# A change to a kernel

A Trainium2 kernel in Tile for eight cores. Each change is traced through the code before it is run; then its result is given, and at the end why.

## The inputs

From the reference program:

~~~python
D_MODEL = 1024
BATCH = 1
SEQ = 256
DEPTH = 1
EPS = 1e-5
NEG_INF = -1e30
A_HEADS = 8
A_HEAD_DIM = 64
A_WIDTH = A_HEADS * A_HEAD_DIM
A_PATTERNS = ((128, 1), (512, 4), (2048, 16))
A_QBLOCK = 64
B_HEADS = 8
B_NOPE = 64
B_ROPE = 32
B_V = 64
B_WIDTH = B_HEADS * B_V
Q_LORA = 256
KV_LORA = 128
ROPE_THETA = 10000.0
B_QBLOCK = 128
OFF_QA = 0
OFF_KA = OFF_QA + A_WIDTH
OFF_VA = OFF_KA + A_WIDTH
OFF_CQ = OFF_VA + A_WIDTH
OFF_CKV = OFF_CQ + Q_LORA
OFF_KR = OFF_CKV + KV_LORA
OFF_GA = OFF_KR + B_ROPE
OFF_GB = OFF_GA + D_MODEL
IN_COLS = OFF_GB + D_MODEL
N_EXPERTS = 32
TOP_K = 4
D_EXPERT = D_MODEL
SWIGLU_LIMIT = 7.0
SWIGLU_ALPHA = 1.702
MOE_BLOCK = 256
kernel_name = "hybrid_dilated_mla_moe_encoder"
_drawn_inputs = setup_float32
def setup_float32(seed: int = 0) -> dict:
    key = jax.random.key(0)
    ks = jax.random.split(key, 20)
    n = jax.random.normal
    f = jnp.float32
    return {
        "x": n(ks[0], (BATCH, SEQ, D_MODEL), f),
        "norm1_g": 1.0 + 0.02 * n(ks[1], (DEPTH, D_MODEL), f),
        "w_in": n(ks[2], (DEPTH, D_MODEL, IN_COLS), f) * D_MODEL ** -0.5,
        "q_a_norm_g": 1.0 + 0.02 * n(ks[3], (DEPTH, Q_LORA), f),
        "kv_a_norm_g": 1.0 + 0.02 * n(ks[4], (DEPTH, KV_LORA), f),
        "w_uq": n(ks[5], (DEPTH, Q_LORA, B_HEADS, B_NOPE + B_ROPE), f) * Q_LORA ** -0.5,
        "w_uk": n(ks[6], (DEPTH, KV_LORA, B_HEADS, B_NOPE), f) * KV_LORA ** -0.5,
        "w_uv": n(ks[7], (DEPTH, KV_LORA, B_HEADS, B_V), f) * KV_LORA ** -0.5,
        "w_a_out": n(ks[8], (DEPTH, A_WIDTH, D_MODEL), f) * A_WIDTH ** -0.5,
        "w_b_out": n(ks[9], (DEPTH, B_WIDTH, D_MODEL), f) * B_WIDTH ** -0.5,
        "w_o": n(ks[10], (DEPTH, D_MODEL, D_MODEL), f) * D_MODEL ** -0.5,
        "norm2_g": 1.0 + 0.02 * n(ks[11], (DEPTH, D_MODEL), f),
        "w_router": n(ks[12], (DEPTH, D_MODEL, N_EXPERTS), f) * D_MODEL ** -0.5,
        "b_router": 0.01 * n(ks[13], (DEPTH, N_EXPERTS), f),
        "w_gate_up": n(ks[14], (DEPTH, N_EXPERTS, D_MODEL, 2 * D_EXPERT), f) * D_MODEL ** -0.5,
        "b_gate_up": 0.02 * n(ks[15], (DEPTH, N_EXPERTS, 2 * D_EXPERT), f),
        "w_down": n(ks[16], (DEPTH, N_EXPERTS, D_EXPERT, D_MODEL), f) * D_EXPERT ** -0.5,
        "b_down": 0.02 * n(ks[17], (DEPTH, N_EXPERTS, D_MODEL), f),
        "final_g": 1.0 + 0.02 * n(ks[18], (D_MODEL,), f),
    }
def setup_float32(seed=0):
    import zlib
    import numpy as np
    out = dict(_drawn_inputs(seed))
    spreads = {}
    factors = {'q_a_norm_g': 8.0,
     'kv_a_norm_g': 5.21,
     'b_gate_up': 5.153,
     'b_down': 24.136,
     'final_g': 24.584,
     'norm2_g': 3.252,
     'b_router': 4.075}
    for name, (base, spread) in spreads.items():
        noise = np.random.default_rng([zlib.crc32(name.encode()), seed]).standard_normal(out[name].shape)
        drawn = base * np.exp(spread * noise) if base else spread * noise
        out[name] = __import__('jax').numpy.asarray(drawn.astype(out[name].dtype))
    for name, factor in factors.items():
        out[name] = (out[name] * factor).astype(out[name].dtype)
    return out
def setup_inputs():
    return {k: jnp.asarray(v).astype(jnp.bfloat16) for k, v in setup_float32(0).items()}
~~~

## The kernel

This version passes the check below. Parts that the changes do not touch are left out, as marked.

~~~python
import numpy as np
import ml_dtypes
import concourse.bass as bass
from concourse import mybir
BF = mybir.dt.bfloat16
F32 = mybir.dt.float32
ALU = mybir.AluOpType
ACTF = mybir.ActivationFunctionType
AX = mybir.AxisListType
G = [list(range(8))]
EPS = 1e-5
CAP = 64
NA = 12
NM = 4
NB = 2
HOLD = (6, 8, 10)
SPLIT = (5, 7, 4)
WARM = (4, 10, 10, 10)
FILL = (2, 5, 1, 0)
OFF_CQ, OFF_GA, OFF_GB = 1536, 1952, 2976
S8 = ("core_a", "core_b", "hbm")
def input_shard_spec():
    return {
        "w_uq": (None, None, S8, None),
        "w_uk": (None, None, S8, None),
        "w_uv": (None, None, S8, None),
        "w_a_out": (None, None, ("core_a", "core_b")),
        "w_b_out": (None, None, ("core_a", "core_b")),
        "w_o": (None, None, S8),
        "w_router": (None, S8, None),
        "w_gate_up": (None, S8, None, None),
        "b_gate_up": (None, S8, None),
        "w_down": (None, S8, None, None),
        "b_down": (None, S8, None),
    }
def _consts():
    core = np.zeros((8, 128, 16))
    for c in range(8):
        core[c, :, c] = 1
        core[c, :, 8] = -8.0 * 2.0 ** (-(c + 1.0))
    inv = 10000.0 ** (-np.arange(0, 32, 2, dtype=np.float64) / 32)
    ang = inv[:, None] * np.arange(256)[None, :]
    cs = np.concatenate([np.tile(np.cos(ang), (2, 1)), np.tile(np.sin(ang), (2, 1))], axis=1)
    return core.astype(np.float32), cs.astype(np.float32)
def kernel(tc, ins, outs):
# ... lines 46 to 49 left out
    cs_d = nc.inline_tensor(cs_np, name="cs_const")
    pid = nc.sync.partition_id()
    from contextlib import ExitStack
    st = ExitStack()
    with st:
        pool = st.enter_context(tc.sbuf_pool(name="keep", bufs=1))
        wpool = st.enter_context(tc.sbuf_pool(name="wts", bufs=NA))
        pp_ = tc.psum_pool(name="ps", bufs=8)
        psum = pp_.__enter__()
        fp = tc.sbuf_pool(name="front", bufs=1)
        front = fp.__enter__()
        ep = tc.sbuf_pool(name="early", bufs=1, side="right")
        early = ep.__enter__()
        def ps(shape, dt=F32, name="pst"):
            return psum.tile(shape, dt, name=name, tag="ps")
        x = ins["x"][0]
        w_in = ins["w_in"][0]
        xs = front.tile([128, 2, 1024], BF, name="xs", tag="xs")
        for t in range(2):
            nc.sync.dma_start(out=xs[:, t, :], in_=x[t * 128:(t + 1) * 128, :])
        vr = early.tile([19, 128], BF, name="vr")
        for o, n, v in ((0, 8, ins["norm1_g"][0]), (8, 8, ins["norm2_g"][0]), (16, 2, ins["q_a_norm_g"][0]), (18, 1, ins["kv_a_norm_g"][0])):
            nc.scalar.dma_start(out=vr[o:o + n, :], in_=v.rearrange("(k p) -> k p", p=128))
        identf = front.tile([128, 128], F32, name="identf")
        nc.gpsimd.memset(identf[:], 1.0)
        nc.gpsimd.affine_select(out=identf[:], in_=identf[:], compare_op=ALU.is_equal, fill=0.0, base=0, pattern=[[-1, 128]], channel_multiplier=1)
        identt = pool.tile([128, 128], BF, name="identt")
        nc.gpsimd.tensor_copy(identt[:], identf[:])
        ident = identt[:]
        dist = early.tile([128, 512], BF, name="dist", tag="dist")
        nc.gpsimd.iota(dist[:], pattern=[[128, 2], [-1, 256]], base=0, channel_multiplier=1, allow_small_or_imprecise_dtypes=True)
        colm = early.tile([128, 16], BF, name="colm")
        nc.gpsimd.iota(colm[:], pattern=[[1, 16]], base=0, channel_multiplier=0, allow_small_or_imprecise_dtypes=True)
        rowm = early.tile([128, 3], F32, name="rowm")
        rowi = early.tile([128, 3], mybir.dt.int32, name="rowi")
        nc.gpsimd.iota(rowi[:, 0:1], pattern=[[0, 1]], base=0, channel_multiplier=1)
        pidg = nc.gpsimd.partition_id()
        onesf = front.tile([128, 128], F32, name="onesf")
        mhalf = pool.tile([128, 4], F32, name="mhalf")
        wrm = pool.tile([128, 512], BF, name="wrm")
        wqk = early.tile([128, 8, 2, 96], BF, name="wqk")
        for j in range(2):
            nc.sync.dma_start(out=wqk[:, :, j, 0:64], in_=w_in[:, bass.ds(pid * 64 + 512 * j, 64)].rearrange("(k p) c -> p k c", p=128))
        wl = early.tile([128, 8, 416], BF, name="wl")
        nc.sync.dma_start(out=wl[:], in_=w_in[:, OFF_CQ:OFF_CQ + 416].rearrange("(k p) c -> p k c", p=128))
        core = pool.tile([128, 16], F32, name="core")
        nc.sync.dma_start(out=core[:], in_=core_d[bass.ds(pid, 1), :, :].rearrange("o p c -> (o p) c"))
        onehot = core[:, 0:8]
        csn = early.tile([128, 512], F32, name="csn")
        nc.sync.dma_start(out=csn[64:96, :], in_=cs_d[:, :])
        cmul_t = early.tile([128, 512], BF, name="cmul")
        abias_t = early.tile([128, 512], BF, name="abias")
        cmul = cmul_t[:].rearrange("p (t j) -> p t j", t=2)
        abias = abias_t[:].rearrange("p (t j) -> p t j", t=2)
        cw = pool.tile([128, 516], BF, name="cw")
        upper = cw[:, 0:128]
        ones = cw[:, 128:256]
        iota1 = cw[:, 256:256 + CAP]
        wide = cw[:, 320:516]
        pair = pool.tile([128, 128], F32, name="pair")
        wuq = early.tile([128, 2, 96], BF, name="wuq")
        nc.sync.dma_start(out=wuq[:], in_=ins["w_uq"][0].rearrange("(k p) h e -> p k (h e)", p=128))
        wuk = early.tile([128, 64], BF, name="wuk")
        nc.sync.dma_start(out=wuk[:], in_=ins["w_uk"][0].rearrange("p h e -> p (h e)"))
        wuv = early.tile([128, 64], BF, name="wuv")
        nc.sync.dma_start(out=wuv[:], in_=ins["w_uv"][0].rearrange("p h e -> p (h e)"))
        wv = early.tile([128, 8, 64], BF, name="wv")
        nc.sync.dma_start(out=wv[:], in_=w_in[:, bass.ds(pid * 64 + 1024, 64)].rearrange("(k p) c -> p k c", p=128))
        wg = front.tile([128, 8, 2, 256], BF, name="wg")
        for j, off in enumerate((OFF_GA, OFF_GB)):
            nc.sync.dma_start(out=wg[:, :, j, :], in_=w_in[:, bass.ds(pid // 2 * 256 + off, 256)].rearrange("(k p) c -> p k c", p=128))
        wao = front.tile([128, 8, 256], BF, name="wao")
        nc.sync.dma_start(out=wao[0:64], in_=ins["w_a_out"][0].rearrange("(h e) c -> e h c", e=64))
        nc.sync.dma_start(out=wao[64:128], in_=ins["w_b_out"][0].rearrange("(h e) c -> e h c", e=64))
        xc = front.tile([128, 2, 128], BF, name="xc")
        wo = front.tile([128, 4, 2, 128], BF, name="wo")
        nc.sync.dma_start(out=wo[:], in_=ins["w_o"][0].rearrange("(s p t) c -> p s t c", p=128, t=2))
        g2c = front.tile([128, 1], F32, name="g2c")
        wr = front.tile([128, 32], BF, name="wr")
        nc.gpsimd.dma_start(out=wr[:], in_=ins["w_router"][0])
        brt = front.tile([128, 32], BF, name="brt")
        nc.gpsimd.dma_start(out=brt[:], in_=ins["b_router"][0:1, :].to_broadcast([128, 32]))
        bgr = front.tile([64, 128], BF, name="bgr")
        nc.gpsimd.dma_start(out=bgr[:], in_=ins["b_gate_up"][0].rearrange("e (k p) -> (e k) p", p=128))
        bdn = pool.tile([128, 1024], BF, name="bdn")
        nc.vector.memset(bdn[:], 0.0)
        nc.gpsimd.dma_start(out=bdn[0:4], in_=ins["b_down"][0])
        fgr = front.tile([4, 256], BF, name="fgr")
        nc.gpsimd.dma_start(out=fgr[:], in_=ins["final_g"].rearrange("(q c) -> q c", q=4))
        prev = []
        chunks = {}
        def stream(wp, e, kind, idx, after=None):
            wt = wp.tile([128, 8, 512], BF, name="wt", tag="wt")
            if kind == "d":
                src = ins["w_down"][0, e, :, idx * 512:(idx + 1) * 512]
            else:
                off = (0 if kind == "g" else 1024) + idx * 512
                src = ins["w_gate_up"][0, e, :, off:off + 512]
            if (e, kind, idx) == (3, "d", 1):
                pieces = [(0, 8, 0, 256), (0, 4, 256, 512), (4, 6, 256, 512), (6, 8, 256, 512)]
            elif after is not None:
                n = SPLIT[len(hold) - 1]
                pieces = [(0, n, 0, 512), (n, 8, 0, 512)] if n else [(0, 8, 0, 512)]
            else:
                pieces = [(0, 8, 0, 512)]
            for q, (k0, k1, c0, c1_) in enumerate(pieces):
                d = nc.sync.dma_start(out=wt[:, k0:k1, c0:c1_], in_=src[k0 * 128:k1 * 128, c0:c1_].rearrange("(k p) f -> p k f", p=128))
                two = len(pieces) == 2
                if q == 0:
                    link(d, None if two else after)
                else:
                    link(d, after if two else None, two)
            chunks[(e, kind, idx)] = wt
        def link(d, after, throttle=True):
            if after is not None:
                tc.add_manual_dep(d.ins, after.ins.name, mybir.DependencyInfo(mybir.DependencyClass.Sync, mybir.DependencyReason.DATA), reason="exchange first")
            if throttle and len(prev) >= 2:
                tc.add_manual_dep(d.ins, prev[-2].ins.name, mybir.DependencyInfo(mybir.DependencyClass.Sync, mybir.DependencyReason.DATA), reason="stream depth")
            prev.append(d)
        order = [(e, k, i) for e in range(4) for (k, i) in (("g", 0), ("u", 0), ("g", 1), ("u", 1), ("d", 0), ("d", 1))]
        hold = {}
        for o in order[:HOLD[0]]:
            stream(wpool, *o)
        ET = mybir.EngineType
# ... lines 174 to 176 left out
        nc.vector.memset(onesf[:], 1.0)
        nc.vector.memset(mhalf[:], -0.5)
        m4 = early.tile([128, 2, 512], BF, name="m4", tag="pT")
        nc.vector.scalar_tensor_tensor(dist[:], dist[:], -1.0, dist[:], ALU.mult, ALU.max)
# ... lines 181 to 183 left out
        for i, m in enumerate((4, 16)):
            nc.vector.tensor_scalar(m4[:, i, 0:256].rearrange("p (a b) -> p a b", b=m), colm[:, 0:m].unsqueeze(1).to_broadcast([128, 256 // m, m]), rowm[:, i + 1:i + 2], None, ALU.is_equal)
        nc.vector.tensor_tensor(m4[:, 1, 0:256], m4[:, 0, 0:256], m4[:, 1, 0:256], ALU.add)
        nc.vector.scalar_tensor_tensor(cmul, dist[:].rearrange("p (t j) -> p t j", t=2), 64.0, m4[:, 1, 0:256].unsqueeze(1).to_broadcast([128, 2, 256]), ALU.is_le, ALU.add)
        nc.vector.tensor_scalar(m4[:, 0], cmul_t[:], 0.0, -8e30, ALU.is_equal, ALU.mult)
        pw = ps([128, 512], name="pw")
        def warm(n, src=None):
            for _ in range(n):
                l = wrm[:, 0:128] if src is None else src
                nc.tensor.matmul(pw[:], l, wrm[:], start=True, stop=True)
        warm(7)
        ssq = front.tile([128, 2], F32, name="ssq")
        xj = front.tile([128, 2, 1024], BF, name="xj", tag="mt")
        hT32 = early.tile([128, 8, 256], F32, name="hT32", tag="t8")
        hT = front.tile([128, 2, 8, 256], BF, name="hT")
        e1 = front.tile([128, 2], F32, name="e1")
        rs1 = front.tile([128, 2], F32, name="rs1")
        pvc = ps([128, 19], BF, name="pvc")
        nc.tensor.transpose(pvc[:], vr[:], ident[0:19, 0:19])
        vc = pool.tile([128, 19], F32, name="vc")
        nc.vector.tensor_copy(vc[:], pvc[:])
        g2 = vc[:, 8:16]
        g1b = vc[:, 0:8].unsqueeze(2).to_broadcast([128, 8, 128])
        tk = [slice(0, 128), slice(128, 256)]
        for t in range(2):
            nc.scalar.activation(xj[:, t, :], xs[:, t, :], ACTF.Square, accum_out=ssq[:, t:t + 1])
        for t in range(2):
            pt = ps([128, 8, 128], BF, name="pt")
            for k in range(8):
                nc.tensor.transpose(pt[:, k, :], xs[:, t, k * 128:(k + 1) * 128], ident)
            nc.vector.tensor_tensor(hT32[:, :, tk[t]], pt[:], g1b, ALU.mult)
            nc.scalar.copy(hT[:, 0, :, tk[t]], hT32[:, :, tk[t]])
        nc.gpsimd.tensor_copy(wqk[:, :, 0, 64:96], wl[:, :, 384:416])
        nc.gpsimd.tensor_scalar(wqk[:, :, 1, 64:80], wl[:, :, 400:416], -1.0, None, ALU.mult)
        nc.gpsimd.tensor_copy(wqk[:, :, 1, 80:96], wl[:, :, 384:400])
        warm(6)
        nc.vector.tensor_scalar(e1[:], ssq[:], 1.0 / 1024, EPS, ALU.mult, ALU.add)
        nc.gpsimd.tensor_tensor(rs1[:], e1[:], mhalf[:, 0:2], ALU.pow)
        for t in range(2):
            nc.vector.tensor_tensor(hT[:, 1, :, tk[t]], hT32[:, :, tk[t]], hT[:, 0, :, tk[t]], ALU.subtract)
        nc.vector.tensor_scalar(e1[:], e1[:], EPS, None, ALU.mult)
        grp = early.tile([128, 4, 2, 256], F32, name="grp", tag="t8")
        r1, r2, p0, p1 = (grp[:, i] for i in range(4))
        diag = early.tile([128, 2, 128], F32, name="diag", tag="diag")
        nc.vector.scalar_tensor_tensor(abias_t[:], dist[:], core[:, 8:9], m4[:, 0], ALU.mult, ALU.add)
        for t in range(2):
            nc.vector.tensor_scalar(diag[:, t, :], identf[:], rs1[:, t:t + 1], None, ALU.mult)
        nc.gpsimd.tensor_copy(g2c[:], vc[:, bass.ds(pidg + 8, 1)])
        nc.gpsimd.tensor_copy(xc[:], xs[:, :, bass.ds(pidg * 128, 128)])
        nc.gpsimd.memset(cw[:, 0:256], 1.0)
        nc.gpsimd.affine_select(out=upper, in_=upper, compare_op=ALU.is_ge, fill=0.0, base=0, pattern=[[1, 128]], channel_multiplier=-1)
        nc.gpsimd.iota(iota1, pattern=[[1, CAP]], base=1, channel_multiplier=0, allow_small_or_imprecise_dtypes=True)
        nc.gpsimd.memset(wide, 0.0)
        for b in range(8):
            nc.gpsimd.affine_select(out=wide[:, 67:128], in_=wide[:, 67:128], compare_op=ALU.not_equal, fill=1.0, base=-64 * b, pattern=[[-1, 61]], channel_multiplier=4)
        sel4 = front.tile([4, 32, 4], BF, name="sel4")
        nc.gpsimd.tensor_copy(sel4[:], ident[0:4, 0:4].unsqueeze(1).to_broadcast([4, 32, 4]))
        nc.gpsimd.memset(pair[:], 1.0)
        pv3 = pair[:].rearrange("p (a q) -> p a q", q=4)
        nc.gpsimd.affine_select(out=pv3, in_=pv3, compare_op=ALU.is_ge, fill=0.0, base=0, pattern=[[-4, 32], [0, 4]], channel_multiplier=1)
        nc.gpsimd.affine_select(out=pv3, in_=pv3, compare_op=ALU.is_ge, fill=0.0, base=3, pattern=[[4, 32], [0, 4]], channel_multiplier=-1)
        wuqs = early.tile([128, 2, 32], BF, name="wuqs")
        def proj(dst, lhs, vs=(0, 1)):
            for v in vs:
                for k in range(8):
                    nc.tensor.matmul(dst, lhs(k), hT[:, v, k, :], start=(v == 0 and k == 0), stop=(v == 1 and k == 7))
        def split(dst, src):
            nc.scalar.copy(dst[0], src)
            nc.vector.tensor_tensor(dst[1], src, dst[0], ALU.subtract)
        pa = [ps([96, 256], name=f"pa{j}") for j in range(2)]
        plat = [ps([128, 256], name=f"plat{m}") for m in range(3)]
# ... lines 255 to 257 left out
        pR = ps([128, 256], name="pR")
        nc.tensor.matmul(pR[:], onesf[:], diag[:].rearrange("p t j -> p (t j)"), start=True, stop=True)
        R1 = front.tile([128, 256], F32, name="R1")
        nc.scalar.copy(R1[:], pR[:])
        R1h = front.tile([128, 128], F32, name="R1h")
        R1b = R1h[:].unsqueeze(1).to_broadcast([128, 4, 128])
        cs1 = early.tile([128, 2, 256], F32, name="cs1")
# ... lines 265 to 268 left out
        qka = early.tile([64, 2, 256], F32, name="qka", tag="pT")
        for j in range(2):
            nc.vector.tensor_tensor(qka[:, j, :], pa[j][0:64], R1[0:64], ALU.mult)
        sq = early.tile([128, 3, 256], F32, name="sq")
        cnh = [early.tile([128, 3, 256], BF, name=f"cnh{v}") for v in range(2)]
        rsl = front.tile([128, 2, 2], F32, name="rsl")
        scq = front.tile([128, 2], F32, name="scq")
        R2 = early.tile([64, 256], F32, name="R2")
        qkb = early.tile([128, 2, 256], F32, name="qkb")
        def lat(m):
            proj(plat[m][:], lambda k: wl[:, k, m * 128:(m + 1) * 128])
        def late_evac(m):
            gv = vc[:, 16 + m:17 + m]
            nc.scalar.activation(cnh[0][:, m, :], plat[m][:], ACTF.Copy, scale=gv)
            nc.vector.scalar_tensor_tensor(cnh[1][:, m, :], plat[m][:], gv, cnh[0][:, m, :], ALU.mult, ALU.subtract)
            nc.scalar.activation(sq[:, m, :], plat[m][:], ACTF.Square)
        def rowstat(w, ms):
            pst = ps([128, 2], name=f"pstat{w}")
            for t in range(2):
                for m in ms:
                    nc.tensor.matmul(pst[:, t:t + 1], sq[:, m, tk[t]], onesf[:, 0:1], start=(m == ms[0]), stop=(m == ms[-1]))
            return pst
        def rowscale(w, pst, width):
            nc.vector.scalar_tensor_tensor(rsl[:, w, :], pst[:], 1.0 / width, e1[:], ALU.mult, ALU.add)
            nc.gpsimd.tensor_tensor(rsl[:, w, :], rsl[:, w, :], mhalf[:, 0:2], ALU.pow)
        lat(2)
        late_evac(2)
        nc.vector.tensor_tensor(r1[64:96, 1], pa[0][64:96], cs1[64:96, 0], ALU.mult)
        nc.vector.tensor_tensor(r2[64:96, 1], pa[1][64:96], cs1[64:96, 1], ALU.mult)
        nc.gpsimd.tensor_tensor(qkb[64:96, 1], r1[64:96, 1], r2[64:96, 1], ALU.add)
        sa = [ps([128, 256], name=f"sa{t}") for t in range(2)]
        for t in range(2):
            nc.tensor.matmul(sa[t][:], qka[:, 0, tk[t]], qka[:, 1, :], start=True, stop=False)
            nc.tensor.matmul(sa[t][:], ident, abias[:, t, :], start=False, stop=True)
        st1 = rowstat(1, (2,))
        nm0 = front.tile([128, 2], F32, name="nm0")
        l0 = front.tile([128, 2], F32, name="l0")
        for t in range(2):
            nc.vector.tensor_reduce(nm0[:, t:t + 1], sa[t][:], AX.X, ALU.max, negate=True)
            nc.vector.tensor_scalar(nm0[:, t:t + 1], nm0[:, t:t + 1], 0.125, None, ALU.mult)
            nc.scalar.activation(p0[:, t, :], sa[t][:], ACTF.Exp, bias=nm0[:, t:t + 1], scale=0.125)
        rowscale(1, st1, 128)
        half = bass.ds(pidg % 2 * 128, 128)
        nc.gpsimd.tensor_copy(R1h[:], R1[:, half])
        hTt = front.tile([128, 2, 8, 128], BF, name="hTt", tag="xs")
        nc.gpsimd.tensor_copy(hTt[:].rearrange("p v k n -> p (v k) n"), hT[:].rearrange("p v k n -> p (v k) n")[:, :, half])
        for t in range(2):
            nc.vector.scalar_tensor_tensor(p0[:, t, :], p0[:, t, :], 1.0, cmul[:, t, :], ALU.mult, ALU.mult, accum_out=l0[:, t:t + 1])
        lat(0)
        late_evac(0)
        diag2 = early.tile([128, 2, 128], F32, name="diag2", tag="diag")
        for t in range(2):
            nc.vector.tensor_scalar(diag2[:, t, :], identf[:], rsl[:, 1, t:t + 1], None, ALU.mult)
        nc.vector.reciprocal(l0[:], l0[:])
        for t in range(2):
            nc.vector.tensor_scalar(p0[:, t, :], p0[:, t, :], l0[:, t:t + 1], None, ALU.mult)
# ... lines 325 to 329 left out
        pR2 = ps([64, 256], name="pR2")
        nc.tensor.matmul(pR2[:], onesf[:, 0:64], diag2[:].rearrange("p t j -> p (t j)"), start=True, stop=True)
        nc.scalar.copy(R2[:], pR2[:])
        nc.vector.tensor_tensor(qkb[0:64, 1, :], pkn[:], R2[:], ALU.mult)
        po = ps([128, 256], name="po")
        def transp(which, p):
            pp = ps([128, 2, 256], F32, name="pp")
            pT = early.tile([128, 2, 256], F32, name=f"pT{which}", tag="pT")
            for t in range(2):
                for j in range(2):
                    nc.tensor.transpose(pp[:, j, tk[t]], p[:, t, j * 128:(j + 1) * 128], identf[:])
            nc.scalar.copy(pT[:], pp[:])
            return pT
        def weigh(which, pT):
            for j in range(2):
                nc.tensor.matmul(po[which * 64:which * 64 + 64, :], vab[:, which, j, :], pT[:, j, :], start=(j == 0), stop=(j == 1))
# ... lines 346 to 356 left out
        nc.vector.tensor_tensor(r1[64:96, 0], pqk[64:96], csv[:, 0], ALU.mult)
        nc.vector.tensor_tensor(qkb[64:96, 0], r1[64:96, 0], r2[64:96, 0], ALU.add)
        st0 = rowstat(0, (0, 1))
        rowscale(0, st0, 256)
        nc.vector.tensor_scalar(scq[:], rsl[:, 0, :], 96.0 ** -0.5, None, ALU.mult)
        sb = [ps([128, 256], name=f"sb{t}") for t in range(2)]
        for t in range(2):
            nc.tensor.matmul(sb[t][:], qkb[0:96, 0, tk[t]], qkb[0:96, 1, :], start=True, stop=True)
        pv = [ps([128, 2, 64], name=f"pv{w}") for w in range(2)]
        for t in range(2):
            for v in range(2):
                for k in range(8):
                    nc.tensor.matmul(pv[0][:, t, :], hT[:, v, k, tk[t]], wv[:, k, :], start=(v == 0 and k == 0), stop=(v == 1 and k == 7))
            for v in range(2):
                nc.tensor.matmul(pv[1][:, t, :], cnh[v][:, 2, tk[t]], wuv[:], start=(v == 0), stop=(v == 1))
        nm1 = front.tile([128, 2], F32, name="nm1")
        l1 = front.tile([128, 2], F32, name="l1")
        for t in range(2):
            nc.vector.tensor_reduce(nm1[:, t:t + 1], sb[t][:], AX.X, ALU.max, negate=True)
            nc.vector.tensor_tensor(nm1[:, t:t + 1], nm1[:, t:t + 1], scq[:, t:t + 1], ALU.mult)
            nc.scalar.activation(p1[:, t, :], sb[t][:], ACTF.Exp, bias=nm1[:, t:t + 1], scale=scq[:, t:t + 1], accum_out=l1[:, t:t + 1])
# ... lines 378 to 380 left out
        vab = early.tile([128, 2, 2, 64], F32, name="vab", tag="dist")
# ... lines 382 to 388 left out
        osb = front.tile([128, 2, 256], BF, name="osb")
# ... lines 390 to 392 left out
        o8 = front.tile([128, 8, 2, 128], BF, name="o8", tag="mt")
        for v in range(2):
            for t in range(2):
                dup = o8[:].rearrange("p (s t) v n -> p s t v n", t=2)[:, :, t, v, :]
                src = osb[:, v, tk[t]].unsqueeze(1).to_broadcast([128, 4, 128])
                hold["o"] = nc.vector.tensor_copy(dup, src) if v else nc.scalar.copy(dup, src)
        def gather(cc, i, dst, src):
            inc = cc.remote_dma_broadcast_einops(dst[:], src, remote_sem=cc.sems[i], repeat="R p f -> S p R f")
            cc.wait_inc(cc.sems[i], inc, acquire=[dst[:]])
        ev_o = front.tile([128, 8, 256], BF, name="ev_o")
        ev_m = front.tile([128, 8, 512], BF, name="ev_m")
        ev_x = pool.tile([128, 8, 194], F32, name="ev_x")
        c1 = tc.collective(replica_groups=G, shared_outs=[ev_o[:], ev_m[:], ev_x[:]], sems=3)
        cc1 = c1.__enter__()
        inc = cc1.remote_dma_broadcast_einops(ev_o[:], o8[:].rearrange("p s v n -> p s (v n)"), remote_sem=cc1.sems[0], rearrange="R p S f -> S p R f")
        cc1.wait_inc(cc1.sems[0], inc, acquire=[ev_o[:]])
        for i in range(HOLD[0], HOLD[1]):
            stream(wpool, *order[i], after=hold["o"] if i == HOLD[0] else None)
        xcT = front.tile([128, 256], F32, name="xcT")
# ... lines 412 to 425 left out
        wrg = front.tile([128, 32], F32, name="wrg")
        nc.vector.tensor_scalar(wrg[:], wr[:], g2c[:], None, ALU.mult)
        bgu = pool.tile([128, 4, 16], F32, name="bgu")
        nc.scalar.copy(bgu[:].rearrange("p e k -> p (e k)"), pbg[:])
        fgb = pool.tile([128, 256], BF, name="fgb")
        nc.scalar.copy(fgb[:], pfg[:])
        tg = front.tile([128, 2, 256], F32, name="tg")
# ... lines 433 to 435 left out
        py = [ps([128, 256], name=f"py{j}") for j in range(2)]
# ... lines 437 to 442 left out
        mt = front.tile([128, 2, 256], F32, name="mt", tag="mt")
        for j in range(2):
            nc.vector.scalar_tensor_tensor(mt[:, j], tg[:, j], 1.0, py[j][:], ALU.add, ALU.mult)
        ms = front.tile([128, 256], F32, name="ms")
        nc.vector.tensor_tensor(ms[:], mt[:, 0, :], mt[:, 1, :], ALU.add)
        mrg = front.tile([128, 2, 256], BF, name="mrg")
# ... lines 449 to 459 left out
        x1T = front.tile([128, 256], F32, name="x1T")
# ... lines 461 to 465 left out
        pay = front.tile([128, 194], F32, name="pay")
        pf = pay[:, 128:194].rearrange("p (t l) -> p t l", t=2)
# ... lines 468 to 484 left out
        L = pool.tile([128, 2, 33], F32, name="L")
# ... lines 486 to 488 left out
        rs2 = pool.tile([128, 2], F32, name="rs2")
        nc.vector.tensor_scalar(rs2[:].unsqueeze(2), L[:, :, 32:33], 1.0 / 1024, EPS, ALU.mult, ALU.add)
        nc.gpsimd.tensor_tensor(rs2[:], rs2[:], mhalf[:, 0:2], ALU.pow)
        lg = pool.tile([128, 2, 32], F32, name="lg")
        top = pool.tile([128, 2, 8], F32, name="top")
        nv0 = pool.tile([128, 2], F32, name="nv0")
        ex = pool.tile([128, 2, 32], F32, name="ex")
        sm = pool.tile([128, 2], F32, name="sm")
# ... lines 497 to 499 left out
        exm = pool.tile([128, 2, 8, 4], F32, name="exm")
# ... lines 501 to 503 left out
        el = pool.tile([128, 2, 4], F32, name="el")
        nc.vector.tensor_reduce(el[:], exm[:].rearrange("p t r e -> p t e r"), AX.X, ALU.add)
        mk = pool.tile([128, 2, 4], BF, name="mk")
# ... lines 507 to 514 left out
        pos = pool.tile([128, 2, 4], F32, name="pos")
        nc.vector.tensor_tensor(pos[:], pcs[:], mk[:], ALU.mult)
        sel = pool.tile([128, 8, CAP], BF, name="sel")
        nc.vector.tensor_tensor(sel[:], iota1.unsqueeze(1).to_broadcast([128, 8, CAP]), pos[:].rearrange("p t e -> p (t e)").unsqueeze(2).to_broadcast([128, 8, CAP]), ALU.is_equal)
        selr = pool.tile([128, 2, 4 * CAP], BF, name="selr")
# ... lines 520 to 522 left out
        ovm = pool.tile([128, 1], F32, name="ovm")
        nc.vector.tensor_reduce(ovm[:], pcn[:], AX.X, ALU.max)
        ovf = pool.tile([128, 1], mybir.dt.int32, name="ovf")
        nc.vector.tensor_scalar(ovf[:], ovm[:], CAP + 0.5, None, ALU.is_gt)
        gl = pool.tile([128, 2, 4], BF, name="gl")
# ... lines 528 to 534 left out
        selg = pool.tile([128, 8, 2, CAP], BF, name="selg")
        nc.gpsimd.tensor_tensor(selg[:], sel[:].unsqueeze(2).to_broadcast([128, 8, 2, CAP]), gl[:].rearrange("p t e -> p (t e)").unsqueeze(2).unsqueeze(3).to_broadcast([128, 8, 2, CAP]), ALU.mult)
        man.__exit__(None, None, None)
        fp.__exit__(None, None, None)
        late = st.enter_context(tc.sbuf_pool(name="late", bufs=1, reuse_waits="tile"))
        work = st.enter_context(tc.sbuf_pool(name="work", bufs=2, reuse_waits="tile"))
        yin = late.tile([128, 2, 8, 128], BF, name="yin")
        for t in range(2):
            nc.gpsimd.tensor_tensor(yin[:, t], xv[:, :, t * 128:(t + 1) * 128], onehot.unsqueeze(2).to_broadcast([128, 8, 128]), ALU.mult)
        def overflow():
            NS = 256 - CAP
            with tc.sbuf_pool(name="ovp", bufs=1) as op, tc.sbuf_pool(name="ovw", bufs=1) as ow:
                with tc.For_i(0, 4) as e:
                    one = bass.ds(e, 1)
                    sel2 = op.tile([128, 2, 3, 64], BF, name="sel2")
                    posm = op.tile([128, 2, 3], F32, name="posm")
                    glf = op.tile([128, 2, 1], F32, name="glf")
                    bge = op.tile([128, 16], F32, name="bge")
# ... lines 553 to 559 left out
                    sr2 = op.tile([128, 2, NS], BF, name="sr2")
                    sg2 = op.tile([128, 2, NS], BF, name="sg2")
# ... lines 562 to 564 left out
                    xg2 = op.tile([128, 8, NS], BF, name="xg2")
# ... lines 566 to 570 left out
                    act2 = op.tile([128, 8, NS], BF, name="act2")
                    with tc.For_i(0, 8) as f:
                        wt2 = ow.tile([128, 2, 8, 128], BF, name="wt2")
                        bf2 = ow.tile([128, 2], F32, name="bf2")
# ... lines 575 to 581 left out
                        gu2 = ow.tile([128, 3, NS], F32, name="gu2")
                        nc.vector.tensor_scalar(gu2[:, 0, :], pq[:, 0, :], bf2[:, 0:1], 7.0, ALU.add, ALU.min)
                        nc.vector.tensor_scalar(gu2[:, 1, :], pq[:, 1, :], bf2[:, 1:2], 7.0, ALU.add, ALU.min)
                        nc.vector.tensor_scalar(gu2[:, 1, :], gu2[:, 1, :], -7.0, None, ALU.max)
                        nc.scalar.activation(gu2[:, 2, :], gu2[:, 0, :], ACTF.Tanh, scale=0.851)
                        nc.vector.scalar_tensor_tensor(gu2[:, 0, :], gu2[:, 2, :], 1.0, gu2[:, 0, :], ALU.add, ALU.mult)
                        nc.vector.scalar_tensor_tensor(act2[:, bass.ds(f, 1), :].rearrange("p o s -> p (o s)"), gu2[:, 1, :], 1.0, gu2[:, 0, :], ALU.add, ALU.mult)
                    sT2 = op.tile([96, 2, 2, 128], BF, name="sT2")
                    pq = ps([96, 2, 2, 128], BF, name="pq")
                    for b in range(2):
                        for t in range(2):
                            nc.tensor.transpose(pq[:, b, t, :], sg2[:, t, b * 96:(b + 1) * 96], ident)
                    nc.scalar.copy(sT2[:], pq[:])
                    with tc.For_i(0, 8) as c:
                        wd2 = ow.tile([128, 8, 128], BF, name="wd2")
                        nc.gpsimd.dma_start(out=wd2[:], in_=ins["w_down"][0, one, :, bass.ds(c * 128, 128)].rearrange("o (k p) f -> p (o k) f", p=128))
                        pq = ps([96, 2, 128], name="pq")
                        for b in range(2):
                            for k in range(8):
                                nc.tensor.matmul(pq[:, b, :], act2[:, k, b * 96:(b + 1) * 96], wd2[:, k, :], start=(k == 0), stop=(k == 7))
                        y2 = ow.tile([96, 2, 128], BF, name="y2")
# ... lines 603 to 607 left out
                        for t in range(2):
                            yt = yin[:, t, bass.ds(c, 1), :].rearrange("p o n -> p (o n)")
                            nc.vector.tensor_tensor(yt, yt, pq[:, t, :], ALU.add)
        xg = late.tile([128, 8, 4 * CAP], BF, name="xg")
        for b in range(4):
# ... lines 613 to 617 left out
            if b % 2 == 0:
                nc.vector.tensor_tensor(xg[:, b * 2:b * 2 + 2, :], pg[:], g2[:, b * 2:b * 2 + 2].unsqueeze(2).to_broadcast([128, 2, 256]), ALU.mult)
            else:
                for j in range(2):
                    nc.scalar.mul(xg[:, b * 2 + j, :], pg[:, j, :], g2[:, b * 2 + j:b * 2 + j + 1])
# ... lines 623 to 627 left out
        for i, o in enumerate(order[NA + NM:]):
            stream(wpool2 if i < NB else wpool, *o)
        acc_ = st.enter_context(tc.psum_pool(name="acc", bufs=1, reuse_waits="tile"))
        psum = st.enter_context(tc.psum_pool(name="ps2", bufs=3, reuse_waits="tile"))
        acc = [[acc_.tile([128, 2, 256], F32, name=f"acc{h}{g}") if h + g < 2 else None for g in range(2)] for h in range(2)]
        last = [acc_.tile([128, 256], F32, name=f"last{t}") for t in range(2)]
        def at(h, g, t):
            return last[t][:] if h + g == 2 else acc[h][g][:, t, :]
        sgT = late.tile([128, 4, 256], BF, name="sgT")
        gT = late.tile([128, 256], BF, name="gT")
        def prep_t():
            pst = ps([128, 4, 256], BF, name="pst2")
            for j in range(4):
                for t in range(2):
                    nc.tensor.transpose(pst[:, j, t * 128:(t + 1) * 128], selg[:, t * 4 + j].rearrange("p d s -> p (d s)"), ident)
            nc.scalar.copy(sgT[:], pst[:])
            pgT = last[0][0:4, 0:128].bitcast(BF)
            for t in range(2):
                nc.tensor.transpose(pgT[:, t * 128:(t + 1) * 128], gl[:, t, :], ident)
            nc.vector.memset(gT[:], 0.0)
            nc.scalar.copy(gT[0:4], pgT)
        def prep():
            for h in range(2):
                for g in range(2):
                    q = h * 2 + g
                    c = slice(q * 256, (q + 1) * 256)
                    for t in range(2):
                        nc.tensor.matmul(at(h, g, t), ident, yin[:, t].rearrange("p r c -> p (r c)")[:, c], start=(t == 0 or h + g == 2), stop=False)
                        nc.tensor.matmul(at(h, g, t), gT[:, t * 128:(t + 1) * 128], bdn[:, c], start=False, stop=False)
        def ship(h, gs):
            if len(gs) == 2:
                nc.vector.tensor_copy(part[h][:, :, 0, :], acc[h][0][:])
                nc.scalar.copy(part[h][:, :, 1, :], acc[h][1][:])
            else:
                if gs[0]:
                    nc.vector.tensor_copy(part[h][:, 0, 1, :], last[0][:])
                    nc.scalar.copy(part[h][:, 1, 1, :], last[1][:])
                else:
                    nc.scalar.copy(part[h][:, :, 0, :], acc[h][0][:])
            g = slice(gs[0], gs[-1] + 1)
            i = h + gs[0] if len(gs) == 1 else 0
            inc = cc2.remote_dma_broadcast_einops(rcv[h][:, :, g, :], part[h][:, :, g, :], remote_sem=cc2.sems[i], rearrange="R (S p) t g c -> S (R p) t g c")
            cc2.wait_inc(cc2.sems[i], inc, acquire=[rcv[h][:, :, g, :]])
        part = [late.tile([128, 2, 2, 256], BF, name=f"part{h}") for h in range(2)]
        rcv = [late.tile([128, 2, 2, 256], BF, name=f"rcv{h}") for h in range(2)]
        ev_f = late.tile([128, 8, 256], BF, name="ev_f")
        ev_s = late.tile([128, 8, 1], F32, name="ev_s")
        man2 = tc.manual_schedule(engines={ET.PE, ET.DVE, ET.Activation, ET.Pool, ET.SP})
        man2.__enter__()
        acts = {}
        def fill(n, src):
            pw2 = ps([128, 512], name="pw2")
            for _ in range(n):
                nc.tensor.matmul(pw2[:], src, wrm[:], start=True, stop=True)
        def gateup_mm(e, hf):
            pgu = ps([128, 2, 4, CAP], name="pgu")
            for j, kind in enumerate("gu"):
                if (e, kind, hf) == (3, "u", 1):
                    fill(FILL[0], chunks[(3, "g", 1)][:, 0, 0:128])
                w = chunks[(e, kind, hf)]
                for f in range(4):
                    for k in range(8):
                        nc.tensor.matmul(pgu[:, j, f, :], w[:, k, f * 128:(f + 1) * 128], xg[:, k, e * CAP:(e + 1) * CAP], start=(k == 0), stop=(k == 7))
            return pgu
        def swiglu(e, hf, pgu):
            if hf == 0:
                acts[e] = work.tile([128, 8, CAP], BF, name="act")
            act = acts[e]
            gu = work.tile([128, 2, 4, CAP], F32, name="gu")
            bv = bgu[:, e, :].rearrange("p (j h f) -> p j h f", j=2, h=2)[:, :, hf, :]
            th = work.tile([128, 4 * CAP], F32, name="th")
            gg = gu[:, 0].rearrange("p f s -> p (f s)")
            uu = gu[:, 1].rearrange("p f s -> p (f s)")
            nc.vector.tensor_tensor(gu[:, 0], pgu[:, 0], bv[:, 0].unsqueeze(2).to_broadcast([128, 4, CAP]), ALU.add)
            nc.vector.tensor_scalar(gg, gg, 7.0, None, ALU.min)
            nc.scalar.activation(th[:], gg, ACTF.Tanh, scale=0.851)
            nc.vector.tensor_tensor(gu[:, 1], pgu[:, 1], bv[:, 1].unsqueeze(2).to_broadcast([128, 4, CAP]), ALU.add)
            nc.vector.tensor_scalar(uu, uu, 7.0, -7.0, ALU.min, ALU.max)
            nc.vector.scalar_tensor_tensor(gg, th[:], 1.0, gg, ALU.add, ALU.mult)
            nc.vector.scalar_tensor_tensor(act[:, hf * 4:(hf + 1) * 4, :].rearrange("p f s -> p (f s)"), uu, 1.0, gg, ALU.add, ALU.mult)
        def gateup(e, hf):
            swiglu(e, hf, gateup_mm(e, hf))
        def down_mm(e, h):
            w = chunks[(e, "d", h)]
            pd = ps([128, 256], name="pd")
            for k in range(8):
                for g in range(2):
                    nc.tensor.matmul(pd[g * 64:g * 64 + 64, :], acts[e][:, k, :], w[:, k, g * 256:(g + 1) * 256], start=(k == 0), stop=(k == 7))
            ys = work.tile([128, 256], BF, name="ys")
            nc.scalar.mul(ys[:], pd[:], 0.5)
            return ys
        def quarter_mm(e, h, g, pd, k0, k1):
            w = chunks[(e, "d", h)]
            for k in range(k0, k1):
                r = slice(k % 2 * 64, k % 2 * 64 + 64)
                nc.tensor.matmul(pd[r, :], acts[e][:, k, :], w[:, k, g * 256:(g + 1) * 256], start=(k < 2), stop=(k >= 6))
        def halve(pd):
            ys = work.tile([128, 256], BF, name="ys")
            nc.scalar.mul(ys[:], pd[:], 0.5)
            return ys
        def combine(e, h, ys, gs=(0, 1)):
            for t in range(2):
                for g in gs:
                    r = slice(g * 64, g * 64 + 64) if len(gs) == 2 else slice(0, 128)
                    nc.tensor.matmul(at(h, g, t), sgT[r, e, t * 128:(t + 1) * 128], ys[r, :], start=False, stop=(e == 3 and (t == 1 or h + g == 2)))
        c2 = tc.collective(replica_groups=G, shared_outs=[rcv[0][:], rcv[1][:], ev_f[:], ev_s[:]], sems=5)
        cc2 = c2.__enter__()
        gateup(0, 0)
        gateup(0, 1)
        for e in range(4):
            if e < 3:
                gateup(e + 1, 0)
            if e == 0:
                prep_t()
            if e == 3:
                fill(FILL[1], part_src)
                y0 = down_mm(e, 0)
                combine(e, 0, y0)
                ship(0, (0, 1))
                pq = [ps([128, 256], name=f"pq{g}") for g in range(2)]
                quarter_mm(e, 1, 0, pq[0], 0, 8)
                yq0 = halve(pq[0])
                quarter_mm(e, 1, 1, pq[1], 0, 8)
                combine(e, 1, yq0, (0,))
                yq1 = halve(pq[1])
                ship(1, (0,))
                combine(e, 1, yq1, (1,))
                ship(1, (1,))
            else:
                y0 = down_mm(e, 0)
                y1 = down_mm(e, 1)
                gateup(e + 1, 1)
                if e == 0:
                    prep()
                combine(e, 0, y0)
                combine(e, 1, y1)
                part_src = y1[:, 0:128]
        fo = late.tile([128, 256], BF, name="fo")
        fss = pool.tile([128, 1], F32, name="fss")
        fj = late.tile([128, 256], F32, name="fj")
        pf2 = [ps([128, 256], name=f"pf2{i}") for i in range(2)]
        for h, g in ((0, 0), (0, 1), (1, 0), (1, 1)):
            if h:
                fill(FILL[2 + g], part[1][:, 0, g, 0:128])
            for i in range(2):
                for t in range(2):
                    off = 67 - t * 64 - (h * 2 + g)
                    nc.tensor.matmul(pf2[i][:], wide[:, off:off + 128], rcv[h][:, t, g, :], start=(h + g + t == 0), stop=(h + g + t == 3))
        nc.vector.tensor_tensor(fo[:], pf2[0][:], fgb[:], ALU.mult)
        gather(cc2, 3, ev_f, fo[:])
        nc.scalar.activation(fj[:], pf2[1][:], ACTF.Square, accum_out=fss[:])
        pfs = ps([128, 1], name="pfs")
        nc.tensor.matmul(pfs[:], pair[:], fss[:], start=True, stop=True)
        frs = pool.tile([128, 1], F32, name="frs")
        nc.vector.tensor_scalar(frs[:], pfs[:], 1.0 / 1024, EPS, ALU.mult, ALU.add)
        nc.gpsimd.tensor_tensor(frs[:], frs[:], mhalf[:, 0:1], ALU.pow)
        gather(cc2, 4, ev_s, frs[:])
        c2.__exit__(None, None, None)
        ov = out[0].flatten().rearrange("(r m c) -> m r c", r=8, m=128)
        for r in range(8):
            if r in (4, 7):
                nc.scalar.mul(ev_f[:, r, :], ev_f[:, r, :], ev_s[:, r, :])
            else:
                nc.vector.tensor_scalar(ev_f[:, r, :], ev_f[:, r, :], ev_s[:, r, :], None, ALU.mult)
        for r0, r1_ in ((0, 2), (2, 5), (5, 8)):
            nc.sync.dma_start(out=ov[:, r0:r1_, :], in_=ev_f[:, r0:r1_, :])
        man2.__exit__(None, None, None)
~~~

## The check

Each version is built for the chip and then run in the instruction-level simulator with its race detector on. The run must end, and the outputs must be finite and agree with the reference within bounds. A version can fail by a data race, a semaphore race, a deadlock, NaN or inf, wrong values, a read of memory that it has not written, or a refusal by the build. The simulator fills memory that was never written with NaN and refuses most reads of bytes that still belong to an earlier tile. Tile gives a tile its slot at its first write; tiles of one tag take their slots in the order in which the code first writes them, while other ready work may be reordered; a deadlock over slots is found when the kernel is built. The race detector takes semaphore waits and drains, with what follows from them, as order. Queue order serves between TensorE's matmuls and transposes, except in the row-tile case below; on another engine it does not order a compute instruction's write after an earlier compute instruction's read, whatever the distance. It also counts as data races, when nothing orders them, two engines on one PSUM bank and 32-partition quadrant, reads included; two matmuls from different row tiles of one tiling mode into one bank and quadrant; and two Pool instructions in which different Q7 cores both read or both write the same 16 partitions, the cores being counted from each operand's start partition. A wait on an engine's compute instruction covers its earlier compute instructions. Most reads of SBUF or PSUM bytes last written under another tensor's name are refused, padding included.

## Change 1, to the kernel above

~~~diff
--- before.py
+++ after.py
@@ -730,7 +730,7 @@
                 for g in gs:
                     r = slice(g * 64, g * 64 + 64) if len(gs) == 2 else slice(0, 128)
                     nc.tensor.matmul(at(h, g, t), sgT[r, e, t * 128:(t + 1) * 128], ys[r, :], start=False, stop=(e == 3 and (t == 1 or h + g == 2)))
-        c2 = tc.collective(replica_groups=G, shared_outs=[rcv[0][:], rcv[1][:], ev_f[:], ev_s[:]], sems=5)
+        c2 = tc.collective(replica_groups=G, shared_outs=[rcv[0][:], rcv[1][:], ev_f[:], ev_s[:]], sems=6)
         cc2 = c2.__enter__()
         gateup(0, 0)
         gateup(0, 1)
@@ -740,6 +740,9 @@
             if e == 0:
                 prep_t()
             if e == 3:
+                epsb = pool.tile([128, 1], F32, name="epsb")
+                nc.vector.memset(epsb[:], EPS)
+                nc.scalar.activation(late.tile([128, 1], F32, name="warmed")[:], epsb[:], ACTF.Sqrt)
                 fill(FILL[1], part_src)
                 y0 = down_mm(e, 0)
                 combine(e, 0, y0)
@@ -762,26 +765,33 @@
                 combine(e, 0, y0)
                 combine(e, 1, y1)
                 part_src = y1[:, 0:128]
-        fo = late.tile([128, 256], BF, name="fo")
-        fss = pool.tile([128, 1], F32, name="fss")
+        fo = [late.tile([128, 256], BF, name=f"fo{i}") for i in range(2)]
+        fss = pool.tile([128, 2], F32, name="fss")
         fj = late.tile([128, 256], F32, name="fj")
-        pf2 = [ps([128, 256], name=f"pf2{i}") for i in range(2)]
-        for h, g in ((0, 0), (0, 1), (1, 0), (1, 1)):
-            if h:
-                fill(FILL[2 + g], part[1][:, 0, g, 0:128])
-            for i in range(2):
-                for t in range(2):
-                    off = 67 - t * 64 - (h * 2 + g)
-                    nc.tensor.matmul(pf2[i][:], wide[:, off:off + 128], rcv[h][:, t, g, :], start=(h + g + t == 0), stop=(h + g + t == 3))
-        nc.vector.tensor_tensor(fo[:], pf2[0][:], fgb[:], ALU.mult)
-        gather(cc2, 3, ev_f, fo[:])
-        nc.scalar.activation(fj[:], pf2[1][:], ACTF.Square, accum_out=fss[:])
+        quad = ev_f[:].rearrange("(l q) r c -> l q r c", q=4)
+        def pick(pf, h, g, start, stop):
+            for t in range(2):
+                off = 67 - t * 64 - (h * 2 + g)
+                nc.tensor.matmul(pf[:], wide[:, off:off + 128], rcv[h][:, t, g, :], start=(start and t == 0), stop=(stop and t == 1))
+        for h in range(2):
+            pf = [ps([128, 256], name=f"pf2{i}") for i in range(1 + h)]
+            for g in range(2):
+                if h and g:
+                    fill(FILL[2], part[1][:, 0, 0, 0:128])
+                for p in reversed(pf):
+                    pick(p, h, g, g == 0, g == 1)
+            nc.scalar.activation(fj[:], pf[-1][:], ACTF.Square, accum_out=fss[:, h:h + 1])
+            nc.vector.tensor_tensor(fo[h][:], pf[0][:], fgb[:], ALU.mult)
+            q = slice(h * 2, h * 2 + 2)
+            inc = cc2.remote_dma_broadcast_einops(quad[:, q], fo[h][:].rearrange("(l q) c -> l q c", q=4)[:, q], remote_sem=cc2.sems[3 + h], repeat="R l q c -> S l q R c")
+            cc2.wait_inc(cc2.sems[3 + h], inc, acquire=[quad[:, q]])
         pfs = ps([128, 1], name="pfs")
-        nc.tensor.matmul(pfs[:], pair[:], fss[:], start=True, stop=True)
+        for h in range(2):
+            nc.tensor.matmul(pfs[:], pair[:], fss[:, h:h + 1], start=(h == 0), stop=(h == 1))
         frs = pool.tile([128, 1], F32, name="frs")
-        nc.vector.tensor_scalar(frs[:], pfs[:], 1.0 / 1024, EPS, ALU.mult, ALU.add)
-        nc.gpsimd.tensor_tensor(frs[:], frs[:], mhalf[:, 0:1], ALU.pow)
-        gather(cc2, 4, ev_s, frs[:])
+        nc.scalar.activation(frs[:], pfs[:], ACTF.Sqrt, bias=epsb[:], scale=1.0 / 1024)
+        nc.vector.reciprocal(frs[:], frs[:])
+        gather(cc2, 5, ev_s, frs[:])
         c2.__exit__(None, None, None)
         ov = out[0].flatten().rearrange("(r m c) -> m r c", r=8, m=128)
         for r in range(8):
~~~

### Trace

1. The hunks in order.
 - `sems=6` replaces `sems=5` on the second collective.
 - At `e == 3`: new `epsb` [128,1] F32 in `pool`, a DVE memset of it, and an ACT `Sqrt` into a throwaway `late` tile `warmed`.
 - `fo` becomes two [128,256] BF tiles, and `fss` grows to [128,2].
 - `pf2` (two PSUM tiles, one pass) becomes one tile for h=0 and two for h=1, with `pick` issuing the matmuls. One `fill` remains, between g=0 and g=1 of h=1.
 - The send of `fo` becomes two sends into `quad[:, q]`, a view of `ev_f`, on semaphores 3 and 4.
 - `pfs` is two accumulating matmuls.
 - `frs` is computed by ACT `Sqrt` and a DVE reciprocal instead of a DVE affine and a Pool `pow`.
 - `ev_s` is gathered on semaphore 5.

2. Semaphore indices. `ship(0,(0,1))` takes i=0, `ship(1,(0,))` takes 1+0=1 and `ship(1,(1,))` takes 1+1=2. The new sends use `3 + h` = 3 and 4, and the `frs` gather uses 5. These are six distinct indices for `sems=6`, each used by one transfer and one `wait_inc`, so no increment of another transfer can meet a wait.

3. The `Sqrt` preload. Is a `Tanh` still to come after it? `gateup(3, 0)` is issued at e=2 by `if e < 3`, and `gateup(3, 1)` also at e=2 in the else branch. The preload stands at e=3, so every Tanh precedes it. Later ACT functions are copies, `mul`, Square and Sqrt. The Trainium skill's ScalarE page says cheap functions such as copy are in every set and that the compiler places loads where needed, so values are safe either way. `epsb` is written whole by the memset before both reads, and the DVE-to-ACT dependency is tracked by tile.

4. Selection indices in `pick`. `wide` holds a 1 at column 67 + 4(p mod 16). With off = 67 - 64t - (2h+g), the output row is 4(p mod 16) + 64t + 2h + g.
 - First trip, h=0, g=0, t=0: off=67, rows 0,4,...,60.
 - Middle, h=0, g=1, t=1: off=2, rows 65,69,...,125.
 - Last, h=1, g=1, t=1: off=0, rows 67,...,127.
 The largest slice ends at 67+128=195, inside 196. So h=0 fills rows with m mod 4 in {0,1} and h=1 rows with m mod 4 in {2,3}; the remaining rows receive zeros.

5. Accumulation flags. For each tile, `start` is true only at g=0, t=0 and `stop` only at g=1, t=1. At h=1 the order is pf[1] g0, pf[0] g0, fill, pf[1] g1, pf[0] g1. Could one group's start clear another's bits? Each `ps` tile occupies its own bank, so interleaving is harmless. All four matmuls write all 128 rows and 256 columns, so no element is left unwritten.

6. PSUM slots: `ps2` has bufs=3, with `acc` 3 banks and `last` 2 banks, making 8. First writes at the tail run: pf(h=0), pf21, pf20, pw2, pfs.
 - pw2 needs the slot of pf(h=0), whose readers are the ACT Square and the DVE multiply of h=0. Both stand earlier in the code and need only h=0 matmuls.
 - pfs can take pw2's slot, which nobody reads and which is released once the `fill` matmul has run.
 No reader of a tile waits on a later matmul than the one needing its slot, so no cycle appears. Before these, pd, pq[0] and pq[1] are released by `halve` and by `ys`.

7. Shared bank at h=0: `pf[-1]` and `pf[0]` are the same tile, read by ACT and by DVE. Is this a collision? Tile's bank tracker orders any same-bank pair of two engines within a tensor. At h=1 the two reads fall on different banks.

8. The norm. `fss[:, 0]` receives squares of rows with q in {0,1} and 0 elsewhere; `fss[:, 1]` the others. Both columns are written whole before use. The `pair` matmul sums four rows of each token, over both columns, giving the same 1024-term total as before. Then sqrt(pfs/1024 + EPS) and a reciprocal replace the power -0.5. The bias is a [128,1] SBUF operand and pfs is a PSUM read; ACT may read PSUM. The Sqrt table error is tens of ULP, far below bf16 resolution. The in-place reciprocal precedes the gather, and DVE has one SBUF input there.

9. `fo[h]` is written whole, including the zero rows (0 times finite `fgb`), and has its own buffer per h. Thus the second multiply does not overwrite a source still being sent. `fj` is rewritten by ACT at h=1 after ACT's own h=0 write, and nobody reads it. `fo` adds one tile of 512 bytes per partition; growth is small.

10. Coverage of `ev_f`. `quad[:, 0:2]` names rows 4l and 4l+1, `quad[:, 2:4]` rows 4l+2 and 4l+3. Together they cover all 128 rows for each rank r, once each. The source uses the same (l q) split, so row m goes to row m. Both waits acquire their halves, and the final scaling reads `ev_f` after both. The two transfers never write one byte twice.

11. Legality of that view. The source is l (32, four partitions apart), q (2, one partition apart), c (256): two axes on partitions. The skill's DMA page warns that an SBUF-side DMA pattern whose non-leading dim steps whole partitions builds but mis-addresses, because the partition comes from dim 0 alone. Handed over as one plain descriptor, q=1 would run past the 512-byte row of `fo`. The operand goes to an einops helper with l and q as named axes; the passing `ship` lets that helper split a partition axis, `(S p)` and `(R p)`, although there each piece keeps one partition axis. The printed lines do not show whether q is lowered to separate transfers. This question stays open and carries most of the risk.

12. Order of the sends. Each core issues send 3 after its h=0 multiply, which depends only on `ship(0)`, before waiting on semaphore 3. Send 4 follows `ship(1)` on both quarters. All cores run the same order, so each wait is met by sends that do not depend on it. The `fill` source `part[1][:, 0, 0, 0:128]` was written by ACT in `ship(1,(0,))`, which precedes it, and reading it beside an outgoing send is read against read.

13. Weighing. Indices, flags, slots, semaphores and arithmetic all close. The riskiest new access is the send through `quad[:, q]`. The line supporting it is the matching axis names `R l q c -> S l q R c` on both sides; the doubt is the two partition axes, which could end in a refusal or in reads past `fo`. The forecast is a pass, held with little confidence.

Verdict before the run: it passes the check (chance of passing: 54 in 100).

### Result

The version was refused by the build.

~~~text
AssertionError: an SBUF operand that walks partition rows in a dim other than its first is built with AP.rearrange_multi_partition, not passed as a plain AP: AP(tensor=Tile(name='ev_f_1129', shape=VecI64([128, 8, 256]), dtype=dt.bfloat16, base_partition=0, manual_sbuf_range=None, manual_base_name=None, donated_from=None), offset=0, ap=[[8192, 32], [2048, 2], [256, 8], [1, 256]], const_val=None, runtime_checks=(), dep_tracking_offset=None)
~~~

## Trying a fix

Step 11 left this open. The refused operand is `quad[:, 0:2]`: in `ev_f` a partition row is 2048 elements, so `[8192, 32]` and `[2048, 2]` both walk partitions. The `fo[h]` source has the same form. One q per send leaves partitions to the first dim alone.

~~~diff
--- before.py
+++ after.py
@@ -731,5 +731,5 @@
                     r = slice(g * 64, g * 64 + 64) if len(gs) == 2 else slice(0, 128)
                     nc.tensor.matmul(at(h, g, t), sgT[r, e, t * 128:(t + 1) * 128], ys[r, :], start=False, stop=(e == 3 and (t == 1 or h + g == 2)))
-        c2 = tc.collective(replica_groups=G, shared_outs=[rcv[0][:], rcv[1][:], ev_f[:], ev_s[:]], sems=6)
+        c2 = tc.collective(replica_groups=G, shared_outs=[rcv[0][:], rcv[1][:], ev_f[:], ev_s[:]], sems=8)
         cc2 = c2.__enter__()
         gateup(0, 0)
@@ -783,7 +783,6 @@
             nc.scalar.activation(fj[:], pf[-1][:], ACTF.Square, accum_out=fss[:, h:h + 1])
             nc.vector.tensor_tensor(fo[h][:], pf[0][:], fgb[:], ALU.mult)
-            q = slice(h * 2, h * 2 + 2)
-            inc = cc2.remote_dma_broadcast_einops(quad[:, q], fo[h][:].rearrange("(l q) c -> l q c", q=4)[:, q], remote_sem=cc2.sems[3 + h], repeat="R l q c -> S l q R c")
-            cc2.wait_inc(cc2.sems[3 + h], inc, acquire=[quad[:, q]])
+            for q in (h * 2, h * 2 + 1):
+                gather(cc2, 3 + q, quad[:, q], fo[h][:].rearrange("(l q) c -> l q c", q=4)[:, q])
         pfs = ps([128, 1], name="pfs")
         for h in range(2):
@@ -792,5 +791,5 @@
         nc.scalar.activation(frs[:], pfs[:], ACTF.Sqrt, bias=epsb[:], scale=1.0 / 1024)
         nc.vector.reciprocal(frs[:], frs[:])
-        gather(cc2, 5, ev_s, frs[:])
+        gather(cc2, 7, ev_s, frs[:])
         c2.__exit__(None, None, None)
         ov = out[0].flatten().rearrange("(r m c) -> m r c", r=8, m=128)
~~~

Each send now covers 32 rows four partitions apart, with patterns `[[8192, 32], [256, 8], [1, 256]]` and `[[1024, 32], [1, 256]]`, so no later dim crosses partitions. Semaphores 3 to 6 serve the four sends and 7 serves `frs`, each with one wait. The risks are a helper that wants adjacent partitions in its first dim, and dependency tracking of interleaved rows. A pass is somewhat more likely than not. Chance of passing: 66 in 100.

The patched version passed the check.

The run confirms that the build accepts each send with one partition dim, stepping four rows, and that the outputs and race checks hold; the patched version was not run on a chip. The patch cures the fault. It keeps the early halves but needs two transfers per half instead of one: four sends on semaphores 3 to 6 where the change had two on semaphores 3 and 4. No run tested the `AP.rearrange_multi_partition` form that the message names.

## Why change 1 failed

The deciding rule is the message's: an SBUF operand that walks rows in a dim other than its first must come from `AP.rearrange_multi_partition`, not as a plain AP. The Trainium skill's DMA page gives the ground for it: the partition comes from dim 0 only. Before the change, `gather(cc2, 3, ev_f, fo[:])` handed over whole tiles, whose partition dim was never split.

On a chip. The build refuses this version, so no program exists and nothing reaches a chip.

The trace in hindsight. Step 11 reached the right place and then left it open. It saw "two axes on partitions" and cited the DMA page's warning, but left open that the einops helper might lower q to separate transfers. Nothing printed supports that: the view is made by a plain `rearrange` before the helper sees it. It also wrote out only the source `fo`; the operand that the message names is the destination.

The comparison with `ship` was the test. There, `rcv[h][:, :, g, :]` and `part[h][:, :, g, :]` arrive with one partition dim, and the split `(S p)` is named inside the helper's own pattern. `quad[:, q]` with a slice for q arrives already split over two dims. With a single index for q, as in the patched version, one partition dim is left, and the helper takes it although it steps four rows.

Step 10's account of which rows the halves cover holds, but it did not look at how the operand walks them. Step 13 called the matching axis names support; they say nothing about partition steps. Step 12 speaks of issuing a send "before waiting on semaphore 3", but `cc.wait_inc` executes nothing by default; later accesses to the acquired buffers wait. This did not affect the result. The patched version's pass bears out the new tail's selection and norm, which steps 4, 5 and 8 traced, for the outputs checked.

To carry over. When a change rearranges an SBUF tile so that its partition axis becomes two dims and passes the view to a remote broadcast, write out the [step, count] pairs: the build refused this one as a plain AP because a later dim steps a whole row.
